# A change to a kernel

A Trainium2 kernel in raw Bass. Each change is traced through the code before it is run; then its result is given, and at the end why.

## The inputs

From the reference program:

~~~python
D_MODEL = 1024
BATCH = 1
SEQ = 256
DEPTH = 2
CTX_LEN = 256
GRID_W = 64
N_MOD = 9
D_FF = 2816
NORM_EPS = 1e-6
RWKV_HEAD = 64
D_RWKV = 3 * D_MODEL // 4
RWKV_HEADS = D_RWKV // RWKV_HEAD
DECAY_RANK = 64
ICLR_RANK = 64
GATE_RANK = 128
DECAY_SCALE = 0.606531
GN_EPS = 64e-5
D_FOURIER = D_MODEL // 4
FOURIER_GROUPS = 4
FOURIER_GROUP = D_FOURIER // FOURIER_GROUPS
D_A_IN = 3 * D_RWKV + DECAY_RANK + ICLR_RANK + GATE_RANK
D_EVEN_IN = D_A_IN + D_FOURIER
D_MIX_EVEN = D_RWKV + D_FOURIER
D_CONV = 3 * D_MODEL // 4
CONV_WIDTH = 31
POOL_WIDTHS = (2, 4, 8, 16)
D_POOL = D_MODEL // 4
POOL_GROUP = D_POOL // len(POOL_WIDTHS)
D_ODD_IN = 2 * D_CONV + D_POOL
D_MIX_ODD = D_CONV + D_POOL
DN_ALPHA = (2.0 * DEPTH) ** 0.25
DN_BETA = (8.0 * DEPTH) ** -0.25
LN_EPS = 1e-5
RG_WIDTH = D_MODEL
RG_BLOCKS = 16
RG_BLOCK = RG_WIDTH // RG_BLOCKS
CONV_W = 4
RG_C = 8.0
GLA_HEADS = 4
GLA_DK = (D_MODEL // 2) // GLA_HEADS
GLA_DV = D_MODEL // GLA_HEADS
GLA_RANK = 16
MLA_V = 128
def setup_inputs(seed=0):
    out = dict(first_inputs(seed))
    for name, value in second_inputs(seed + 1).items():
        if name != "x":
            out[name + "_2"] = value
    return out
def setup_inputs(seed=0):
    import zlib
    import numpy as np
    out = dict(_drawn_inputs(seed))
    spreads = {}
    factors = {'ctx': 3.627,
     'c_ctx': 5.616,
     'e_k_k': 6.907,
     'e_gn_w': 6.038,
     'e_gn_b': 8.0,
     'o_conv_b': 8.0,
     'o_cnorm_g': 4.989,
     'o_pool_scale': 3.985,
     'mod_b_2': 4.684,
     'conv_b_2': 8.0,
     'rg_ba_2': 31.733,
     'rg_bx_2': 8.0,
     'gla_wa2_2': 3.402,
     'gla_ba_2': 8.0,
     'gla_norm_g_2': 8.0,
     'q_norm_g_2': 8.0,
     'kv_norm_g_2': 8.0}
    for name, (base, spread) in spreads.items():
        noise = np.random.default_rng([zlib.crc32(name.encode()), seed]).standard_normal(out[name].shape)
        drawn = base * np.exp(spread * noise) if base else spread * noise
        out[name] = __import__('jax').numpy.asarray(drawn.astype(out[name].dtype))
    for name, factor in factors.items():
        out[name] = (out[name] * factor).astype(out[name].dtype)
    return out
~~~

## The kernel

This version passes the check below. Parts that the changes do not touch are left out, as marked.

~~~python
from contextlib import ExitStack
import numpy as np
import concourse.bass as bass
from concourse import mybir
ALU = mybir.AluOpType
ACT = mybir.ActivationFunctionType
AX = mybir.AxisListType
F32 = mybir.dt.float32
I32 = mybir.dt.int32
P = 128
D = 1024
DT = D // P
S = 256
# ... lines 14 to 23 left out
HD = 64
# ... lines 25 to 43 left out
def constant_table():
    parts, at, n = [], {}, 0
    def add(name, a):
        nonlocal n
        full = np.zeros((P, a.shape[1]), np.float32)
        full[:a.shape[0]] = a
        parts.append(full)
        at[name] = (n, a.shape[1])
        n += a.shape[1]
    add("ident", np.eye(P))
# ... lines 54 to 56 left out
    a = 2 * np.pi * np.outer(np.arange(HD), np.arange(HD)) / HD
    four_c = np.concatenate([np.kron(np.eye(2), np.cos(a)), np.kron(np.eye(2), np.sin(a))], 1) / np.sqrt(S * HD)
    b = 2 * np.pi * (np.outer(np.arange(S), np.arange(S)) % S) / S
    four_n = np.concatenate([np.cos(b)[:P], np.cos(b)[P:], -np.sin(b)[:P], -np.sin(b)[P:]], 1)
# ... lines 61 to 68 left out
    i = np.arange(HD)
# ... lines 70 to 72 left out
    for name, sign, pick in (("strict", 1.0, lambda u: u), ("incl", 1.0, lambda u: u | eye), ("nincl", -1.0, lambda u: u | eye),
                             ("nblk", -1.0, lambda u: u & blk), ("noff", -1.0, lambda u: u & ~blk),
                             ("mblk", -1.0, lambda u: u.T & blk)):
        both = np.concatenate([pick(u) for u in up], 1)
        add(name, np.concatenate([both, both], 0) * sign)
    add("eye64", np.concatenate([np.eye(HD)] * 2, 0))
    reset = np.ones((P, S))
    reset[:, ::HD] = 0.0
    add("reset", reset)
    h = HD // 2
    rot = np.zeros((HD, HD))
    rot[np.arange(h) + h, np.arange(h)] = -1.0
    rot[np.arange(h), np.arange(h) + h] = 1.0
    add("rot", rot)
# ... lines 87 to 94 stand in the diff
    add("eps", np.tile(np.array([[1e-6, 64e-5, 1e-5 / ALPHA ** 2, 1e-5, 1.0, 0.0, np.pi / 2]]), (P, 1)))
    at["resident"] = (0, n)
    add("four_n", four_n)
    add("four_c", four_c)
    add("pool", np.concatenate(pool, 1))
    return np.concatenate(parts, 1).astype(np.float32), at
class Events:
# ... lines 102 to 106 left out
    def after(self, chunk, name):
        return self.first[chunk] + self.names[chunk].index(name) + 1
class Chain:
    def __init__(self, eng, sem):
        self.eng, self.sem, self.n = eng, sem, 0
# ... lines 112 to 118 left out
def build(nc, t, out, table_at, stop=None):
    stop = STOP if stop is None else stop
    with ExitStack() as ctx:
        def sb(name, shape, dt=F32):
            return ctx.enter_context(nc.sbuf_tensor(name, shape, dt))
        def sem(name):
            return ctx.enter_context(nc.semaphore(name))
        ncols = table_at["resident"][1]
        CT = sb("CT", [P, ncols])
        VEC = sb("VEC", [P, VEC_ROWS])
        X = sb("X", [P, 2, DT, S])
        Y = sb("Y", [P, DT, 2 * S])
        ARENA = sb("ARENA", [P, AR])
        W = [sb(f"W{i}", [P, SLOT]) for i in range(2)]
        ADAW = sb("ADAW", [P, 2, GROUP, D])
        CB = sb("CB", [P, 2, D])
        JUNK = sb("JUNK", [P, D])
        SIL = sb("SIL", [P, 2, 2 * S])
        RS = sb("RS", [P, 2 * S])
        MOD = sb("MOD", [P, 5, NMOD * DT])
        GS = sb("GS", [P, 2, DT])
        HG = sb("HG", [P, 2, DT])
        SC = sb("SC", [P, 2, DT])
        PSF = ctx.enter_context(nc.psum_tensor("PS", [P, 8 * 512], F32))
        PS = [PSF[:, 512 * i:512 * (i + 1)] for i in range(8)]
# ... lines 144 to 153 left out
        PIECES = 4
        def tab(name):
            a, n = table_at[name]
            return CT[:, a:a + n]
# ... lines 158 to 160 left out
        ident, ones = tab("ident"), tab("ones")
        eps = {e: tab("eps")[:, k:k + 1] for k, e in enumerate(("rms", "gn", "ln", "rms2", "one", "zero", "halfpi"))}
# ... lines 163 to 173 left out
        s_mm = sem("dense_tile_done")
        s_ev = sem("dense_tile_read")
# ... lines 176 to 219 left out
        def wide(c, kt, cols=2 * P):
            return wslot(c)[:, 0:kt * cols].rearrange("p (k n) -> p k n", k=kt)
# ... lines 222 to 242 left out
        YO, FO = X[:, 1, 0:RT], X[:, 1, RT:DT]
        MU = sb("MU", [P, 2, 20])
        OKA = sb("OKA", [P, RT])
        WC = sb("WC", [P, 2, RT, 2])
# ... lines 247 to 267 left out
        def qs(t):
            return slice(TQ * t, TQ * (t + 1))
        def half(g):
            return slice(g * HD, (g + 1) * HD)
        def bank(t, s, g=0):
# ... lines 273 to 282 left out
        def flat(t, s, g=0):
            return bank(t, s, g)[:, 0:TQ * P]
        def part(buf, t):
# ... lines 286 to 329 left out
        FRONT = [([18, 6, 7], [8, 9, 10, 11, 12, 13], [14, 15, 16, 17]),
# ... lines 331 to 383 left out
        def proj_pe(pe, mm, sec, rhs):
            idx = sec["t0"]
            for j, (src, tiles) in enumerate(sec["chunks"]):
                c = sec["w0"] + j
                pe.wait_ge(s_w[c % 2], 32 * (c // 2 + 1))
                kt, n_ = src.shape[1], src.shape[2]
                for q in tiles:
# ... lines 391 to 393 left out
                    for k in range(kt):
                        last = mm(PS[idx % 4][0:m_, 0:S], wide(c, kt, n_)[:, k, q * P:q * P + m_], x(k),
                                  start=(k == 0), stop=(k == kt - 1))
                    last.then_inc(s_mm, 1)
                    idx += 1
        def rwkv_scan_pe(pe, mm, seq):
            lat = seq == 1
            def products(t, s, turn, *pairs):
                for q in range(TQ * t, TQ * (t + 1)):
                    o = slice((q % TQ) * HD, (q % TQ + 1) * HD)
                    for k, (left, right) in enumerate(pairs):
                        for f in range(2):
                            c = slice(q * P + f * HD, q * P + (f + 1) * HD)
                            for g in range(2):
                                x = left(g, f, q) if callable(left) else left[half(g), c]
                                y = right(g, f, q) if callable(right) else right[half(g), c]
                                to = bank(t, s, g)[half(f), o] if turn else bank(t, s, f)[half(g), o]
                                last = mm(to, x, y, start=(k == 0), stop=(k == len(pairs) - 1))
                return last
            def keys(n, which):
# ... lines 414 to 416 left out
            def beside(t, s, left, n):
                for q in range(TQ * t, TQ * (t + 1)):
                    for d in range(2):
                        for g in range(2):
                            c = q * P + d * HD
                            o = (q % TQ) * P
                            if lat:
                                last = mm(bank(t, s, d)[half(g), o:o + P], left[half(g), c:c + HD], kr4(n)[half(g), q, :, d],
                                          start=True, stop=True)
                            else:
                                last = mm(bank(t, s, d)[half(g), o:o + HD], left[half(g), c:c + HD],
                                          kr4(n)[half(g), q, 0, d], start=True, stop=True)
                return last
            def first_b(t, n):
                pe.wait_ge(s_po[t], e_pool.after(n, "KBH"))
                for q in range(TQ * t, TQ * (t + 1)):
                    for d in range(2):
                        for g in range(2):
                            c = q * P + d * HD
                            o = (q % TQ) * P + d * HD
                            last = mm(bank(t, 1)[half(g), o:o + HD], kr4(n)[half(g), q, 0, d], BH[half(g), c:c + HD],
# ... lines 438 to 442 left out
            def turned(t, s, g, src):
                for q in range(TQ * t, TQ * (t + 1)):
                    last = nc.tensor.transpose(bank(t, s, g)[:, (q % TQ) * P:(q % TQ + 1) * P], src[:, q * P:(q + 1) * P],
                                               ident)
                return last
# ... lines 448 to 453 left out
            for n in range(n0, n0 + CH):
# ... lines 455 to 488 left out
                for t in range(NT):
# ... lines 490 to 492 left out
                    turned(t, 1, 0, KH)
                    turned(t, 1, 1, BH).then_inc(s_pp[t], 1)
                for t in range(NT):
# ... lines 496 to 500 left out
                    turned(t, 1, 0, VC).then_inc(s_pp[t], 1)
# ... lines 502 to 504 left out
                for t in range(NT):
                    pe.wait_ge(s_vd[t], e_dve.after(n, "TI"))
                    pe.wait_ge(s_va[t], e_act.after(n, "VT"))
                    products(t, 0, True, (keys(n, 0), MST), (AK, VT0)).then_inc(s_pp[t], 1)
# ... lines 509 to 515 left out
                for t in range(NT):
# ... lines 517 to 520 left out
                    if lat:
                        pe.wait_ge(s_vd[t], e_dve.after(n, "UU0"))
                        products(t, 0, False, (MST, keys(n, 1)), (VT0, ARK), (UU0, ARB[n % 2])).then_inc(s_pp[t], 1)
        def spread(mm, banks, done):
            for g, b in enumerate(banks):
# ... lines 526 to 528 left out
                last.then_inc(done, 1)
        def rwkv_pe(pe, mm, ph):
            m = mixers["rwkv"]
            pe.wait_ge(s_y, ph[2])
            for seq in range(2):
# ... lines 534 to 536 left out
                order = first + middle + last
# ... lines 538 to 579 left out
            for g in range(3):
                mm(PS[g][:, :], tab("half"), YO[:, 2 * g:2 * g + 2, :], start=True, stop=True).then_inc(s_pm, 1)
            pe.wait_ge(s_post, 3)
            for g in range(3):
                mm(PS[3 + g][:, :], tab("half"), PT1[:, 2 * g:2 * g + 2, :], start=True, stop=True).then_inc(s_pm, 1)
# ... lines 585 to 616 left out
        def rwkv_scan_act(act, A, seq):
            def exps(t, n):
                for d in range(2):
                    c = n % CH if d == 0 else CH - 1 - n % CH
                    ex, inc = (0, 1) if d == 0 else (1, 0)
                    end = inc + (HD - 1 if d == 0 else 0)
                    a = c * (HD + 1)
                    qf = Q_[d][:, qs(t)].rearrange("p m c e -> p m (c e)")
                    A(kr4(n)[:, qs(t), 0, d], qf[:, :, a + ex:a + ex + HD], ACT.Exp)
                    if seq == 1:
                        A(kr4(n)[:, qs(t), 1, d], qf[:, :, a + inc:a + inc + HD], ACT.Exp)
                    ins = A(WC[:, n % 2, qs(t), d], qf[:, :, a + end], ACT.Exp)
                ins.then_inc(s_ex[t], 1)
# ... lines 630 to 643 left out
            for n in range(n0, n0 + CH):
# ... lines 645 to 663 left out
                for t in range(NT):
                    act.wait_ge(s_pp[t], e_pe.after(n, "KBT"))
                    A(part(KHT, t), flat(t, 1, 0), ACT.Copy)
                    A(part(BHT, t), flat(t, 1, 1), ACT.Copy, scale=-1.0).then_inc(s_va[t], 1)
# ... lines 668 to 687 left out
        def rwkv_act(act, A, link, ph):
# ... lines 689 to 692 left out
            for seq in range(2):
# ... lines 694 to 696 left out
                def tile(f):
# ... lines 698 to 700 left out
                    if f >= 20:
                        A(U_[:, f - 20], ps, ACT.Copy).then_inc(s_ev, 1)
# ... lines 703 to 706 left out
                    A(target(f), ps, ACT.Copy, scale=MU[:, 0, f:f + 1]).then_inc(s_ev, 1)
                def up(i):
# ... lines 709 to 713 left out
                    A(SG[:, i % 2], PS[idx % 4][:, 0:S], ACT.Sigmoid, bias=vec("e_w0", i)).then_inc(s_ev, 1)
                    act.wait_ge(s_mm, idx + 2)
                    A(KA[d][:, q], PS[(idx + 1) % 4][:, 0:S], ACT.Sigmoid, bias=vec("e_a0", i)).then_inc(s_ev, 1)
# ... lines 717 to 745 left out
            A(CN, PS[3][0:2 * RT, 0:S], ACT.Sqrt, bias=eps["gn"][0:2 * RT], scale=1.0 / HD).then_inc(s_pa, 1)
            for tt in range(2):
                act.wait_ge(s_pm, 11 + tt)
                A(F1[:, tt], PS[1 + tt][:, :].rearrange("p (a b) -> p a b", a=2), ACT.Copy).then_inc(s_pa, 1)
            act.wait_ge(s_pm, 16)
            A(FO, PS[1][:, :].rearrange("p (a b) -> p a b", a=2), ACT.Copy).then_inc(s_pa, 1)
# ... lines 752 to 848 left out
        def rwkv_keys_pool(pool, seq):
# ... lines 850 to 852 left out
            order = [f for of in FRONT[seq] for f in of if f < 20]
            for i in range(2 * RT):
                d, q = divmod(i, RT)
                pool.wait_ge(s_ev, at["up", i] + 2)
                pool.wait_ge(s_shift, before + order.index(6 + q) + 2)
# ... lines 858 to 862 left out
        def rwkv_scan_pool(pool, seq):
# ... lines 864 to 868 left out
            def keys(t, n):
# ... lines 870 to 915 left out
        def rwkv_dve(dve, V, link, ph):
# ... lines 917 to 927 left out
            for seq in range(2):
# ... lines 929 to 963 left out
                for i, f in enumerate(last):
                    tile(f)
                    if i == 0:
                        dve.wait_ge(s_nr, seq + 1)
                        link(V.tensor_scalar(CN, CN, 1e-12, None, ALU.max))
                        V.reciprocal(CN, CN).then_inc(s_cn, 1)
# ... lines 970 to 991 left out
            V.reciprocal(CN, CN).then_inc(s_cn, 1)
# ... lines 993 to 1055 left out
        def conv_phases(layer):
# ... lines 1057 to 1087 left out
            def act1(act, A, link):
                def diagonals(f):
                    if f >= 3:
                        act.wait_ge(s_cp, f - 2)
                    for k in range(PTAPS):
                        last = A(DIAG[:, f % 3, k], ident, ACT.Copy, scale=vec("o_conv_w", CT_ * (VTAPS + k) + f))
                    last.then_inc(s_dg, 1)
                act.wait_ge(s_ev, sec["t0"])
                for f in range(3):
                    diagonals(f)
                for i in range(14):
# ... lines 1099 to 1101 left out
                    if i >= 12:
                        ins = A(PQ[:, i - 12], ps, ACT.Copy)
                    elif i % 4 < 2:
                        ins = A(UP[:, f, PAD:PAD + S], ps, ACT.Copy)
# ... lines 1106 to 1109 left out
                for par in range(2):
                    q = QM.rearrange("p t (g two c) -> p t g two c", g=2, two=2)
                    ins = A(q[:, :, :, par], PS[6 + par][:, 0:S].rearrange("p (t g c) -> p t g c", t=2, g=2), ACT.Copy)
                ins.then_inc(s_cz, 1)
                diagonals(3)
                act.wait_ge(s_cq, 2)
                for g in range(2):
                    ins = A(ZC[:, 6 + g], PS[5][:, g * S:(g + 1) * S], ACT.Copy, scale=vec("o_pool_scale", g))
                ins.then_inc(s_cz, 1)
                for f in range(4, CT_):
                    diagonals(f)
# ... lines 1121 to 1146 left out
            for i in range(3):
                two = slice(2 * i, 2 * i + 2)
# ... lines 1149 to 1174 left out
            def dve2(dve, V, link):
                dve.wait_ge(s_rs, n_rs)
                link(V.reciprocal(RS[:, 0:S], RS[:, 0:S]))
# ... lines 1178 to 1193 left out
        VTOK = X[:, 1].rearrange("p a b -> p (a b)").rearrange("p (t n) -> p t n", t=2)
        AF = ADAW[:, :, :, :].rearrange("p a b c -> p (a b c)")
        def spare(first, *shape):
            a = AF[:, first:first + int(np.prod(shape))]
            names = "abcd"[:len(shape)]
            return a.rearrange(f"p ({' '.join(names)}) -> p {' '.join(names)}", **dict(zip(names, shape)))
        RGW = spare(0, 2, DT, HD)
        WA2 = spare(1024, 512)
        QD, KI, KE = spare(1536, 4, S), spare(2560, 4, S), spare(3584, 4, S)
        KET = spare(4608, 2, 512)
        ZA = spare(5632, S)
        BC, DX = spare(6144, 4, S), spare(7168, 4, S)
        SCO = spare(7168, 4, 4, HD)
        RR = region(12312, [4, S])
        SPL = sb("SPL", [P, 5, DT])
        DEC = sb("DEC", [P, 4, 4])
# ... lines 1210 to 1239 left out
        def gla_phases(layer):
# ... lines 1241 to 1245 left out
            def pe(pe, mm):
# ... lines 1247 to 1257 left out
                for f in range(DT):
                    for g in range(2):
                        pe.wait_ge(s_ev, idx - 3)
                        for b in range(2):
                            h = slice(b * HD, (b + 1) * HD)
# ... lines 1263 to 1281 left out
                for h in range(4):
                    for c in range(4):
                        tok = slice(c * HD, (c + 1) * HD)
# ... lines 1285 to 1289 left out
                for tt in range(2):
                    for h in range(4):
                        last = nc.tensor.transpose(PS[idx % 4][:, h * P:(h + 1) * P], KE[:, h, tt * P:(tt + 1) * P],
                                                   ident)
# ... lines 1294 to 1296 left out
                for h in range(4):
                    for par in range(2):
                        pe.wait_ge(s_ev, idx - 3)
                        r = slice(par * HD, (par + 1) * HD)
# ... lines 1301 to 1306 left out
                for h in range(4):
                    for q in range(2):
                        pe.wait_ge(s_ev, idx - 3)
                        v = slice(h * S + q * P, h * S + (q + 1) * P)
# ... lines 1311 to 1330 left out
            def act(act, A, link):
                act.wait_ge(s_xr, n_sp)
                A(SPL[:, 1], SPL[:, 0], ACT.Exp, scale=-1.0).then_inc(s_ga, 1)
                act.wait_ge(s_ga, e_done)
                A(SPL[:, 2], SPL[:, 1], ACT.Ln, bias=eps["one"]).then_inc(s_ga, 1)
                idx = m["p1"]["t0"]
                for i in range(17):
                    act.wait_ge(s_mm, idx + 1)
                    b = PS[idx % 4][:, 0:S]
                    if i < 8:
                        A(XAP[:, i, 3:S + 3], b, ACT.Copy).then_inc(s_ev, 1)
                    elif i == 8:
                        A(ZA[0:16], b[0:16], ACT.Copy).then_inc(s_ev, 1)
                    elif i < 13:
                        A(QG[:, i - 9], b, ACT.Copy, scale=P ** -0.5).then_inc(s_ev, 1)
                    else:
                        A(KG[:, i - 13], b, ACT.Copy).then_inc(s_ev, 1)
                    idx += 1
                for h in range(4):
                    act.wait_ge(s_mm, idx + 1)
                    A(LA[:, h], PS[idx % 4][:, 0:S], ACT.Identity, bias=vec("gla_ba_2", h)).then_inc(s_ev, 1)
                    idx += 1
                for f in range(DT):
                    for g, (dst, name) in enumerate(((AR_, "rg_ba_2"), (AI, "rg_bx_2"))):
                        act.wait_ge(s_mm, idx + 1)
                        A(dst[:, f], PS[idx % 4][:, 0:S], ACT.Sigmoid, bias=vec(name, f)).then_inc(s_ev, 1)
                        idx += 1
                for i in range(24):
                    act.wait_ge(s_mm, idx + 1)
                    b = PS[idx % 4][:, 0:S]
                    if i < 8:
                        j, tt = i // 2, i % 2
                        A(VTOK[:, tt, j * S:(j + 1) * S], b, ACT.Copy).then_inc(s_ev, 1)
# ... lines 1364 to 1368 left out
                    if i == 0:
# ... lines 1370 to 1372 left out
                        A(DX, DX, ACT.Exp, scale=-1.0).then_inc(s_ga, 1)
                        act.wait_ge(s_ga, 4)
                        A(DX, DX, ACT.Ln, bias=eps["one"]).then_inc(s_ga, 1)
                    elif i == 2:
# ... lines 1377 to 1379 left out
                        A(AR_, AR_, ACT.Exp).then_inc(s_ga, 1)
# ... lines 1381 to 1383 left out
                    elif i == 7:
                        act.wait_ge(s_xr, n_be)
                        A(QD, BC, ACT.Exp)
                        A(KI, BC, ACT.Exp, scale=-1.0)
                        A(KE, DX, ACT.Exp).then_inc(s_ga, 1)
                        bc = BC.rearrange("p h (c e) -> p h c e", c=4)
                        A(DEC[:, :, :], bc[:, :, :, HD - 1], ACT.Exp).then_inc(s_ga, 1)
# ... lines 1391 to 1393 left out
                for g in range(2):
                    act.wait_ge(s_mm, idx + 1)
                    A(RR[:, 2 * g:2 * g + 2], PS[idx % 4][:, :].rearrange("p (a b) -> p a b", a=2), ACT.Sqrt,
                      bias=eps["rms2"], scale=1.0 / S).then_inc(s_ev, 1)
                    idx += 1
            def dve(dve, V, link):
# ... lines 1400 to 1408 left out
                link(V.reciprocal(SPL[:, 3], SPL[:, 3]))
# ... lines 1410 to 1435 left out
                link(V.reciprocal(YH, YH))
                say(V.scalar_tensor_tensor(TH, TH, 2.0, YH, ALU.mult, ALU.mult), n_th)
                for h in range(4):
                    ins = V.tensor_tensor_scan(BC[:, h], tab("reset"), LA[:, h], 0.0, ALU.mult, ALU.add)
# ... lines 1440 to 1461 left out
                for par in range(2):
                    r = slice(par * HD, (par + 1) * HD)
                    for h in range(4):
                        ins = V.scalar_tensor_tensor(sv[r, h, :, par], pv[r, h], 3.0e38,
                                                     tab("incl")[r, 0:HD].unsqueeze(1).to_broadcast([HD, 2, HD]), ALU.min,
# ... lines 1467 to 1487 left out
                link(V.reciprocal(RR, RR))
# ... lines 1489 to 1498 left out
        NH = 8
        CQ = region(0, [3, S])
        QN = region(768, [NH, S])
        KN = region(2816, [NH, S])
        QP = region(4864, [NH, S])
        QR = region(6912, [NH, S])
        KP = region(8960, [S])
        KPR = region(9216, [S])
        COS, SIN = region(9472, [S]), region(9728, [S])
# ... lines 1508 to 1524 stand in the diff
            m = dict(p1=proj([(w[:, :, 0:256], [0, 1]), (w[:, :, 256:448], [0, 1])]))
            m["nrm"] = count["t"]
            count["t"] += 2
            m["up"] = proj([(t["w_q_up_2"][0].rearrange("(k p) n -> p k n", p=P), list(range(16))),
                            (t["w_kv_up_2"][0].rearrange("(k p) n -> p k n", p=P), list(range(12)))])
            m["rot"] = count["t"]
            m["att"] = m["rot"] + 5
            count["t"] = m["att"] + 3 * NH
            wo = t["odd_w_out_2"][0].rearrange("(k p) n -> p k n", p=P)
            m["pout"] = proj([(wo[:, :, 256 * j:256 * (j + 1)], [0, 1]) for j in range(4)])
            m["t1"] = count["t"]
            def first(sp):
                sp.dma_start(POSI[:, :], t["positions_2"][0:1, :].to_broadcast([HD, S])).then_inc(s_pos, 16)
            m["p1"]["first"] = first
            m["phases"] = mla_phases
            return m
        def mla_phases(layer):
# ... lines 1542 to 1547 stand in the diff
                idx = m["nrm"]
                pe.wait_ge(s_ma, 1)
                pe.wait_ge(s_ev, idx)
                for g, tiles in enumerate(((0, 1), (2,))):
                    for q in tiles:
                        last = mm(PS[idx % 4][:, 0:S], ones, SQM[:, q], start=(q == tiles[0]), stop=(q == tiles[-1]))
                    last.then_inc(s_mm, 1)
# ... lines 1555 to 1562 left out
                for part, (off, m_) in enumerate(((0, P), (P, HD))):
                    for h in range(NH):
# ... lines 1565 to 1572 left out
                wk = wide(c, 1, 2048)[:, 0].rearrange("p (h two n) -> p h two n", h=NH, two=2)
                for h in range(NH):
# ... lines 1575 to 1584 left out
                for g in range(4):
                    pe.wait_ge(s_ev, idx - 3)
                    mm(PS[idx % 4][0:HD, :], tab("rot")[0:HD], QP[0:HD, 2 * g:2 * g + 2], start=True, stop=True)\
                        .then_inc(s_mm, 1)
                    idx += 1
                pe.wait_ge(s_ev, idx - 3)
                mm(PS[idx % 4][0:HD, 0:S], tab("rot")[0:HD], KP[0:HD], start=True, stop=True).then_inc(s_mm, 1)
                idx += 1
# ... lines 1593 to 1627 stand in the diff
                idx = m["p1"]["t0"]
                for i in range(4):
                    act.wait_ge(s_mm, idx + 1)
                    if i < 3:
                        A(CQ[:, i], PS[idx % 4][:, 0:S], ACT.Copy).then_inc(s_ev, 1)
                    else:
                        A(KP[0:HD], PS[idx % 4][0:HD, 0:S], ACT.Copy).then_inc(s_ev, 1)
# ... lines 1635 to 1637 left out
                for g in range(2):
                    act.wait_ge(s_mm, idx + 1)
                    A(ANG[:, g], PS[idx % 4][:, 0:S], ACT.Sqrt, bias=eps["rms2"], scale=1.0 / (256, 128)[g])\
                        .then_inc(s_ev, 1)
                    idx += 1
                for i in range(16):
                    act.wait_ge(s_mm, idx + 1)
                    if i < 8:
                        A(QN[:, i], PS[idx % 4][:, 0:S], ACT.Copy, scale=192 ** -0.5).then_inc(s_ev, 1)
                    else:
                        A(QP[0:HD, i - 8], PS[idx % 4][0:HD, 0:S], ACT.Copy, scale=192 ** -0.5).then_inc(s_ev, 1)
                    idx += 1
                for i in range(12):
                    act.wait_ge(s_mm, idx + 1)
                    if i < 8:
                        A(KN[:, i], PS[idx % 4][:, 0:S], ACT.Copy).then_inc(s_ev, 1)
                    else:
                        i -= 8
                        A(VM[:, i // 2, (i % 2) * 512:(i % 2 + 1) * 512], PS[idx % 4][:, :], ACT.Copy)\
                            .then_inc(s_ev, 1)
                    idx += 1
# ... lines 1659 to 1671 stand in the diff
                    dve.wait_ge(s_xr, k)
                dve.wait_ge(s_pos, 16)
                h64 = slice(0, HD)
                link(V.tensor_copy(SIN[h64], POSI[:, :]))
                link(V.tensor_scalar(SIN[h64], SIN[h64], tab("freq")[h64], None, ALU.mult))
                link(V.tensor_scalar(COS[h64], SIN[h64], 1.0 / TWO_PI, 12582912.0, ALU.mult, ALU.add))
# ... lines 1678 to 1686 left out
                link(V.reciprocal(ANG[:, 0:2], ANG[:, 0:2]))
# ... lines 1688 to 1697 left out
                    idx += 1
                dve.wait_ge(s_mm, idx + 1)
                V.tensor_tensor(KPR[h64], PS[idx % 4][h64, 0:S], SIN[h64], ALU.mult).then_inc(s_ev, 1)
                idx += 1
                dve.wait_ge(s_ev, idx)
                link(V.tensor_tensor(QP[h64], QP[h64], COS[h64].unsqueeze(1).to_broadcast([HD, NH, S]), ALU.mult))
# ... lines 1704 to 1738 stand in the diff
        few = [1, 0, 1, 1, 0, 1, 0, 1, 1, 0, 1] + [1] * 4
        F = [ffn(f1[0], d1[0], 2 * S, [2, 1, 1, 2, 1, 1, 2, 1, 1, 1, 1] + [3, 2, 2, 2], 0, 2, 0.5)]
        mixers["rwkv"] = rwkv_plan()
        F += [ffn(f2[0], d2[0], S, [1, 1, 0, 1, 1, 0, 1, 1, 0, 1, 1] + [1] * 4, 0, 8, 0.5),
              ffn(f1[1], d1[1], S, few, 1, 2, 0.5)]
        mixers["conv"] = conv_plan()
# ... lines 1745 to 1759 left out
        def add(kind, *args):
            phases.append((kind, *args))
# ... lines 1762 to 1764 left out
        def sum_squares(T, scale, e, centred=False):
            seqs = T // S
            for i in range(PIECES):
                ks = slice(DT // PIECES * i, DT // PIECES * (i + 1))
                add("squares", [X[:, s, ks] for s in range(seqs)], [SQ[:, ks, s * S:(s + 1) * S] for s in range(seqs)],
# ... lines 1770 to 1835 left out
        def _(sp):
            sp.dma_start(X[:, :, :, :].rearrange("p s k n -> p (s k n)"), t["xT"]).then_inc(s_x, 16)
# ... lines 1838 to 1848 left out
            def load_down(sec, j, u):
                c = sec["w0"] + PAIRS + u
                for g in range(2):
                    ks = slice(g * PAIRS, (g + 1) * PAIRS)
                    sp.dma_start(wide(c, FT)[:, ks], sec["down"][:, ks, bass.ds(j * (2 * P), 2 * P)])\
                      .then_inc(s_w[c % 2], 16)
            for sec in plan:
# ... lines 1856 to 1871 left out
                else:
                    if "first" in sec:
                        sec["first"](sp)
                    for j, (src, tiles) in enumerate(sec["chunks"]):
                        c = sec["w0"] + j
                        free(c)
                        kt, n = src.shape[1], src.shape[2]
                        ns = slice(0, n)
                        halves = [(slice(0, kt // 2), ns), (slice(kt // 2, kt), ns)] if kt > 1 else \
                            [(slice(0, 1), slice(0, n // 2)), (slice(0, 1), slice(n // 2, n))]
                        for ks, cs in halves:
                            sp.dma_start(wide(c, kt, n)[:, ks, cs], src[:, ks, cs]).then_inc(s_w[c % 2], 16)
# ... lines 1884 to 1887 left out
            for i in range(PIECES):
                ks = slice(DT // PIECES * i, DT // PIECES * (i + 1))
                sp.wait_ge(s_xr, n_final - PIECES + 1 + i)
                sp.dma_start(out[:, ks.start * S:ks.stop * S], X[:, 0, ks].rearrange("p k n -> p (k n)")).then_inc(s_out, 16)
# ... lines 1892 to 1910 left out
        def _(pe):
# ... lines 1912 to 1924 left out
            def ffn(sec, n_y):
                T, w0, t0, per = sec["T"], sec["w0"], sec["t0"], sec["per"]
                def unit(u, dyn):
# ... lines 1928 to 1930 left out
                    for q in range(2):
                        for g in range(2):
                            idx = t0 + per * u + (2 * q + g if per == 4 else q)
                            bank = PS[idx % 4]
                            if per == 4 or g == 0:
                                wait_bank(idx, None if dyn is None else dyn * per)
                            o = bank[:, :] if per == 4 else bank[:, g * S:(g + 1) * S]
# ... lines 1938 to 1961 left out
            def total(T, src, kt, n_sq, n_rs):
                if n_rs:
                    pe.wait_ge(s_rs, n_rs)
                for k in range(kt):
                    if k % (kt // len(n_sq)) == 0:
                        pe.wait_ge(s_sq, n_sq[k // (kt // len(n_sq))])
                    last = mm(NORM_PS[:, 0:T], ones, src[:, k, 0:T], start=(k == 0), stop=(k == kt - 1))
# ... lines 1969 to 1974 left out
            for ph in phases:
# ... lines 1976 to 1983 left out
                elif ph[0] == "xsum":
                    pe.wait_ge(s_rs, ph[2])
                    for k in range(DT):
                        for q, v in ph[1][k]:
                            pe.wait_ge(q, v)
                        last = mm(NORM_PS[:, 0:S], ones, X[:, 0, k], start=(k == 0), stop=(k == DT - 1))
# ... lines 1990 to 1996 left out
        def _(act):
            A = nc.scalar.activation
            link = Chain(act, s_act)
            def ffn(sec):
                T, t0, per, k0 = sec["T"], sec["t0"], sec["per"], sec["silu0"]
                def gate(f, u, dyn):
# ... lines 2003 to 2009 left out
                    bank = idx if dyn is None else idx + per
                    A(SIL[:, u % 2, 0:T], PS[bank % 4][:, 0:T], ACT.Silu).then_inc(s_silu, 1)
# ... lines 2012 to 2016 left out
            def squares(src, dst, n_wait, kt=DT):
# ... lines 2018 to 2022 left out
            def root(T, scale, e, n, n_y, n_x):
# ... lines 2024 to 2028 left out
                A(RS[:, 0:T], NORM_PS[:, 0:T], ACT.Sqrt, bias=eps[e], scale=scale).then_inc(s_rs, 1)
# ... lines 2030 to 2058 left out
        def _(dve):
            V = nc.vector
            link = Chain(dve, s_dve)
            def ada(g):
                layer, tile = ADA_GROUPS[g]
                dve.wait_ge(s_adaw[g % 2], 16 * (g // 2 + 1))
                for i in range(GROUP):
                    w = ADAW[:, g % 2, i]
                    if layer == 0:
# ... lines 2068 to 2070 left out
                        V.scalar_tensor_tensor(JUNK[:, :], w, 1.0, CB[:, 1], ALU.mult, ALU.mult,
                                               accum_out=MOD[:, 4, tile + i:tile + i + 1]).then_inc(s_junk, 1)
                    ins = V.scalar_tensor_tensor(w, w, 1.0, CB[:, 1 if layer > 1 else 0], ALU.mult, ALU.mult,
                                                 accum_out=MOD[:, layer, tile + i:tile + i + 1])
                ins.then_inc(s_acc, 1)
                if g + 1 in LAYER_GROUPS:
                    dve.wait_ge(s_acc, g + 1)
                    a = PRE_TILES if layer == 0 else 0
                    for m in (0, 4) if layer == 0 else (layer,):
                        link(V.tensor_tensor(MOD[:, m, a:MT], MOD[:, m, a:MT], bias(layer)[:, a:MT], ALU.add))
            def bias(layer):
                return vec("ada_b", MT * layer, MT) if layer < 2 else vec("mod_b_2", MT * (layer - 2), MT)
            def first_mods():
                per = PRE_TILES // PRE
                for c in range(PRE):
# ... lines 2086 to 2088 left out
                    V.tensor_tensor(MOD[:, 4, a:a + per], pv[:, 1], bias(0)[:, a:a + per], ALU.add)
                    V.tensor_tensor(MOD[:, 0, a:a + per], pv[:, 0], bias(0)[:, a:a + per], ALU.add).then_inc(s_ev, 1)
# ... lines 2091 to 2098 left out
            def ffn(sec):
                T, t0, per, k0 = sec["T"], sec["t0"], sec["per"], sec["silu0"]
                done = [sec["group0"]]
                def rows(slot):
                    for _ in range(slot):
                        ada(done[0])
                        done[0] += 1
# ... lines 2106 to 2123 left out
                for u in range(4):
                    rows(sec["groups"][PAIRS + u])
                    for q in range(2):
# ... lines 2127 to 2129 left out
                        for s in range(T // S):
                            ins = V.scalar_tensor_tensor(X[:, s, n], PS[idx % 4][:, s * S:(s + 1) * S], HG[:, s, n:n + 1],
                                                         X[:, s, n], ALU.mult, ALU.add)
                        ins.then_inc(s_ev, 1)
                dve.wait_ge(s_ev, sec["t1"])
            def rms(layer, k, T, n_rs, g, n_y):
                seqs = T // S
                first = n_y == PIECES
                kt = DT // PIECES
# ... lines 2139 to 2142 left out
                def normed(i):
                    for s in range(seqs):
                        link(V.tensor_tensor(Y[:, i:i + kt, s * S:(s + 1) * S], X[:, s, i:i + kt],
                                             RS[:, s * S:(s + 1) * S].unsqueeze(1).to_broadcast([P, kt, S]),
                                             ALU.mult))
                def modulated(i):
                    for s, m in ((0, layer), (1, 4))[:seqs]:
                        for j in range(i, i + kt):
# ... lines 2151 to 2157 left out
                link(V.reciprocal(RS[:, 0:T], RS[:, 0:T]))
                if first:
                    for i in range(0, DT, kt):
# ... lines 2161 to 2188 left out
            def center(n_ns, n_x):
                dve.wait_ge(s_ns, n_ns)
                link(V.tensor_scalar(RS[:, 0:S], NORM_PS[:, 0:S], 1.0 / D, None, ALU.mult))
                kt = DT // PIECES
# ... lines 2193 to 2197 left out
            def layer_norm(n_rs, at, n_x, then, n_y):
# ... lines 2199 to 2202 left out
                kt = DT // PIECES
# ... lines 2204 to 2251 left out
    both = np.stack([np.asarray(inputs[name]).reshape(S, DT, P) for name in ("x", "ctx")])
# ... lines 2253 to 2267 left out
~~~

## The check

Each version is built for the chip and then run in the instruction-level simulator with its race detector on. The run must end, and the outputs must be finite and agree with the reference within bounds. A version can fail by a data race, a semaphore race, a deadlock, NaN or inf, wrong values, a read of memory that it has not written, or a refusal by the build. The simulator fills memory that was never written with NaN and refuses most reads of bytes that still belong to an earlier tile.

## Change 1, to the kernel above

~~~diff
--- before.py
+++ after.py
@@ -87,8 +87,7 @@
     f = (np.float32(10000.0) ** (-np.arange(h, dtype=np.float32) / np.float32(h))).astype(np.float32)
     add("freq", np.concatenate([f, f])[:, None])
     q = np.arange(P)
-    add("causal", np.concatenate([(np.arange(S)[None] > q[:, None]) * -3.0e38,
-                                  (np.arange(S)[None] > q[:, None] + P) * -3.0e38], 1))
+    add("causal", (np.arange(P)[None] > q[:, None]) * -1.0e30)
     head = (np.arange(RT * P) // HD)[:, None] == np.arange(2 * RT)[None, :]
     add("heads", head.reshape(RT, P, 2 * RT).transpose(1, 0, 2).reshape(P, RT * 2 * RT))
     add("spread", head.T)
@@ -1508,17 +1507,18 @@
         ANG = region(9984, [3, S])
         VM = region(10752, [2, NH * P])
         ZM = region(12800, [NH, S])
-        SCR = spare(512, 2, 2, S)
-        PEX = spare(1536, 2, 2, S)
-        PTR = spare(2560, 2, 2, S)
+        SEEN = [slice(0, P), slice(P, P + S)]
+        PEX = spare(512, 3, P + S)
+        SDIAG = spare(1664, 2, 2, P)
+        PTR = spare(2176, 2, P + S)
         SQM = spare(3584, 3, S)
-        MXS = sb("MXS", [P, 2, 6])
+        MXS = sb("MXS", [P, 3, 6])
         POSI = sb("POSI", [HD, S], I32)
         s_pos = sem("positions_loaded")
         s_ma = sem("mla_scalar_step")
         s_mp = sem("softmax_max_ready")
         s_me = sem("softmax_exp_ready")
-        s_mn = sem("softmax_scaled")
+        s_mn = sem("softmax_diagonals_ready")
         s_mt = sem("probabilities_copied")
         def mla_plan():
             w = t["odd_w_in_2"][0].rearrange("(k p) n -> p k n", p=P)
@@ -1542,6 +1542,12 @@
             m = mixers["mla"]
             n_y = n["y"]
             n_ang, n_lat, n_rope = [bump("x") for _ in range(3)]
+            order = ["s0", "s1"]
+            for h in range(NH):
+                order += [f"s{h + 2}"] * (h + 2 < NH) + [f"t{h}"] + [f"v{h - 1}"] * (h > 0)
+            order += [f"v{NH - 1}"]
+            def done(what, h):
+                return m["att"] + order.index(f"{what}{h}") + 1
             def pe(pe, mm):
                 pe.wait_ge(s_y, n_y)
                 proj_pe(pe, mm, m["p1"], lambda i: lambda k: Y[:, k, 0:S])
@@ -1593,35 +1599,42 @@
                 pe.wait_ge(s_xr, n_rope)
                 pe.wait_ge(s_ev, idx)
                 def scores(h):
-                    o = idx0 + 3 * h
-                    bank = PS[h % 2]
+                    if h >= 3:
+                        pe.wait_ge(s_me, 2 * (h - 2))
+                    bank = PS[h % 3]
                     for qt in range(2):
                         q = slice(qt * P, (qt + 1) * P)
-                        mm(bank[:, qt * S:(qt + 1) * S], QN[:, h, q], KN[:, h], start=True, stop=False)
-                        last = mm(bank[:, qt * S:(qt + 1) * S], QP[0:HD, h, q], KP[0:HD], start=False, stop=True)
+                        keys = slice(0, (qt + 1) * P)
+                        mm(bank[:, SEEN[qt]], QN[:, h, q], KN[:, h, keys], start=True, stop=False)
+                        mm(bank[:, SEEN[qt]], QP[0:HD, h, q], KP[0:HD, keys], start=False, stop=False)
+                        last = mm(bank[:, 2 * qt * P:(2 * qt + 1) * P], ident, tab("causal"), start=False, stop=True)
                     last.then_inc(s_mm, 1)
-                idx0 = idx
+                def turned(h):
+                    pe.wait_ge(s_mn, h + 1)
+                    if h >= 2:
+                        pe.wait_ge(s_mt, h - 1)
+                    bank = PS[3 + h % 2]
+                    for part in range(3):
+                        o = slice(part * P, (part + 1) * P)
+                        last = mm(bank[:, o], PEX[:, h % 3, o], SDIAG[:, h % 2, min(part, 1)], start=True, stop=True)
+                    last.then_inc(s_mm, 1)
                 def values(h):
-                    pe.wait_ge(s_mn, h + 1)
-                    for kt in range(2):
-                        for qt in range(2):
-                            last = nc.tensor.transpose(PS[2][:, kt * S + qt * P:kt * S + (qt + 1) * P],
-                                                       PEX[:, h % 2, qt, kt * P:(kt + 1) * P], ident)
-                    last.then_inc(s_mm, 1)
                     pe.wait_ge(s_mt, h + 1)
-                    for kt in range(2):
-                        last = mm(PS[3][:, 0:S], VM[:, kt, h * P:(h + 1) * P], PTR[:, h % 2, kt], start=(kt == 0),
-                                  stop=(kt == 1))
-                    last.then_inc(s_mm, 1)
+                    if h >= 2:
+                        pe.wait_ge(s_ev, m["att"] + 3 * (h - 1))
+                    bank = PS[6 + h % 2]
+                    mm(bank[:, 0:S], VM[:, 0, h * P:(h + 1) * P], PTR[:, h % 2, 0:S], start=True, stop=False)
+                    mm(bank[:, P:S], VM[:, 1, h * P:(h + 1) * P], PTR[:, h % 2, S:S + P], start=False, stop=True)\
+                        .then_inc(s_mm, 1)
                 scores(0)
+                scores(1)
                 for h in range(NH):
-                    if h + 1 < NH:
-                        if h >= 1:
-                            pe.wait_ge(s_mp, 2 * h)
-                        scores(h + 1)
+                    if h + 2 < NH:
+                        scores(h + 2)
+                    turned(h)
                     if h:
-                        pe.wait_ge(s_ev, idx0 + 3 * h)
-                    values(h)
+                        values(h - 1)
+                values(NH - 1)
                 pe.wait_ge(s_ev, m["pout"]["t0"])
                 proj_pe(pe, mm, m["pout"], lambda i: lambda k: ZM[:, k])
             def act(act, A, link):
@@ -1659,13 +1672,23 @@
                 act.wait_ge(s_xr, n_ang)
                 A(COS[0:HD], COS[0:HD], ACT.Sin)
                 A(SIN[0:HD], SIN[0:HD], ACT.Sin).then_inc(s_ma, 1)
-                for h in range(NH):
+                def exps(h):
                     for qt in range(2):
                         act.wait_ge(s_mp, 2 * h + qt + 1)
-                        if h >= 2:
-                            act.wait_ge(s_ev, m["att"] + 3 * (h - 1))
-                        A(PEX[:, h % 2, qt], SCR[:, h % 2, qt], ACT.Exp, bias=MXS[:, h % 2, qt:qt + 1],
-                          accum_out=MXS[:, h % 2, 2 + qt:3 + qt]).then_inc(s_me, 1)
+                        if h >= 3 and qt == 0:
+                            act.wait_ge(s_mm, done("t", h - 3))
+                        A(PEX[:, h % 3, SEEN[qt]], PS[h % 3][:, SEEN[qt]], ACT.Exp, bias=MXS[:, h % 3, qt:qt + 1],
+                          accum_out=MXS[:, h % 3, 2 + qt:3 + qt]).then_inc(s_me, 1)
+                exps(0)
+                exps(1)
+                for h in range(NH):
+                    if h + 2 < NH:
+                        exps(h + 2)
+                    if h:
+                        act.wait_ge(s_mm, done("v", h - 1))
+                        A(ZM[:, h - 1], PS[6 + (h - 1) % 2][:, 0:S], ACT.Copy).then_inc(s_ev, 3)
+                act.wait_ge(s_mm, done("v", NH - 1))
+                A(ZM[:, NH - 1], PS[6 + (NH - 1) % 2][:, 0:S], ACT.Copy).then_inc(s_ev, 3)
             def dve(dve, V, link):
                 def say(ins, k):
                     ins.then_inc(s_xr, 1)
@@ -1704,35 +1727,33 @@
                 link(V.tensor_tensor(QP[h64], QP[h64], QR[h64], ALU.add))
                 link(V.tensor_tensor(KP[h64], KP[h64], COS[h64], ALU.mult))
                 say(V.tensor_tensor(KP[h64], KP[h64], KPR[h64], ALU.add), n_rope)
-                def soft(h):
-                    dve.wait_ge(s_mm, idx + (1 if h == 0 else 3 * h - 1))
+                def maxima(h):
+                    dve.wait_ge(s_mm, done("s", h))
+                    if h >= 3:
+                        dve.wait_ge(s_mn, h - 2)
                     for qt in range(2):
-                        if h >= 2:
-                            dve.wait_ge(s_me, 2 * (h - 2) + qt + 1)
-                        link(V.tensor_tensor(SCR[:, h % 2, qt], PS[h % 2][:, qt * S:(qt + 1) * S], tab("causal")[:, qt * S:(qt + 1) * S], ALU.add))
-                        V.tensor_reduce(MXS[:, h % 2, qt:qt + 1], SCR[:, h % 2, qt], AX.X, ALU.max, negate=True)\
+                        V.tensor_reduce(MXS[:, h % 3, qt:qt + 1], PS[h % 3][:, SEEN[qt]], AX.X, ALU.max, negate=True)\
                             .then_inc(s_mp, 1)
-                        dve.wait_ge(s_mp, 2 * h + qt + 1)
-                def rest(h):
+                def diagonals(h):
                     dve.wait_ge(s_me, 2 * h + 2)
-                    link(V.reciprocal(MXS[:, h % 2, 4:6], MXS[:, h % 2, 2:4]))
+                    link(V.reciprocal(MXS[:, h % 3, 4:6], MXS[:, h % 3, 2:4]))
+                    if h >= 2:
+                        dve.wait_ge(s_mm, done("t", h - 2))
                     for qt in range(2):
-                        ins = V.tensor_scalar(PEX[:, h % 2, qt], PEX[:, h % 2, qt], MXS[:, h % 2, 4 + qt:5 + qt], None,
-                                              ALU.mult)
+                        ins = V.tensor_scalar(SDIAG[:, h % 2, qt], ident, MXS[:, h % 3, 4 + qt:5 + qt], None, ALU.mult)
                     ins.then_inc(s_mn, 1)
-                def out_(h):
-                    seen = idx + 1 + 3 * h + (1 if h + 1 < NH else 0)
-                    dve.wait_ge(s_mm, seen + 1)
-                    V.tensor_copy(PTR[:, h % 2], PS[2][:, :].rearrange("p (a b) -> p a b", a=2)).then_inc(s_mt, 1)
-                    dve.wait_ge(s_mm, seen + 2)
-                    V.tensor_copy(ZM[:, h], PS[3][:, 0:S]).then_inc(s_ev, 3)
-                    dve.wait_ge(s_ev, idx + 3 * (h + 1))
-                soft(0)
+                def copied(h):
+                    dve.wait_ge(s_mm, done("t", h))
+                    if h >= 2:
+                        dve.wait_ge(s_mm, done("v", h - 2))
+                    V.tensor_copy(PTR[:, h % 2], PS[3 + h % 2][:, 0:P + S]).then_inc(s_mt, 1)
+                maxima(0)
+                maxima(1)
                 for h in range(NH):
-                    rest(h)
-                    if h + 1 < NH:
-                        soft(h + 1)
-                    out_(h)
+                    diagonals(h)
+                    if h + 2 < NH:
+                        maxima(h + 2)
+                    copied(h)
                 proj_add(dve, V, m["pout"])
             add("do", pe, act, dve)
         mixers = {}
~~~

### Trace

**Step 1. Hunks in order.**
- Table: `causal` shrinks from 512 to 128 columns, with value -1.0e30.
- Buffers: `SCR` goes. `PEX` becomes `spare(512, 3, P + S)`, `SDIAG` is new, `PTR` becomes `[2, 384]`, and `MXS` becomes `[P, 3, 6]`. `s_mn` keeps its place under a new label.
- `order` and `done` compute `s_mm` targets.
- PE: `scores` on banks 0 to 2, `turned` on banks 3 and 4, `values` on banks 6 and 7.
- ACT: `exps` reads PSUM directly. ACT also copies `ZM` and increments `s_ev` by 3.
- DVE: `maxima`, `diagonals` and `copied` replace `soft`, `rest` and `out_`.

**Step 2. Space.** `PEX` takes 3*384 = 1152 words, 512 to 1664. `SDIAG` takes 512, up to 2176. `PTR` takes 768, up to 2944. `SQM` starts at 3584, so nothing overlaps. `MXS` grows by 24 bytes per partition while `CT` loses 384 columns, so total space falls.

**Step 3. Scores arithmetic.** For qt=0, keys 0:128 go to columns 0:128 and the mask goes to 0:128. For qt=1, keys 0:256 go to columns 128:384 and the mask to `2*qt*P:(2*qt+1)*P` = 256:384, which holds keys 128:256. Local column > local row is the right causal test in both diagonal blocks. `ident.T @ causal` gives the mask with rows as queries. Could the second `start=True` spoil the first group? It clears written-bits over the whole bank, but the qt=0 group has already issued its three products, and only bits are cleared. The qt=1 products then run with bits set on 128:384, and the mask adds on 256:384. The last product's `stop=True` covers only half the range. The Trainium skill's PSUM page says that flag has no observable effect. -1.0e30 stays finite, and Exp of it gives 0.

**Step 4. Transposition and scaling.** `mm(bank[:, o], PEX[.., o], SDIAG[..])` gives out[k, q] = PEX[q, k] * r[q]. Part 0 is (keys 0, queries 0). Part 1 is (keys 0, queries 1), and part 2 is (keys 1, queries 1). `min(part, 1)` selects diagonals 0, 1, 1. `PTR[0:256]` is therefore key tile 0 for all queries, and `PTR[256:384]` is key tile 1 for queries 128:256. `values` writes columns 0:256 with `start=True`, then adds `VM[:, 1]` on 128:256. The omitted block, late keys for early queries, is zero by causality. The values match. All operands of each product lie in SBUF, at most 256 output columns go to one bank, and contraction is over 128 partitions.

**Step 5. Counts on `s_mm`.** `order` is s0 s1 s2 t0 s3 t1 v0 s4 t2 v1 and so on to s7 t5 v4, t6 v5, t7 v6, v7: 24 names. PE issues `scores(0)`, `scores(1)`, then `scores(h+2)`, `turned(h)`, `values(h-1)`, and last `values(7)`, one increment each, in the same order. The plan reserves `3 * NH` = 24. `s_ev` rises 8*3 = 24 on ACT, reaching `m["pout"]["t0"]`. PE begins the section only after `pe.wait_ge(s_ev, idx)`, so earlier DVE increments precede all of ACT's. The output projection waits for the total, so later increments follow them.

**Step 6. PSUM reuse.** `scores(3)` takes bank 0 after `s_me >= 2`, when both exps of head 0 are complete. Each had waited for its maximum, so DVE's reads are complete too. `scores(7)` needs 10, the end of head 4, which also used bank 1. `turned(2)` takes bank 3 after `s_mt >= 1`; `turned(7)` needs 6, the copy of head 5. `values(2)` takes bank 6 after `s_ev >= att+3`, the copy of head 0; `values(7)` needs att+18, head 5. Banks 0 to 3 start free by `pe.wait_ge(s_ev, idx)`. Earlier users of banks 4, 6 and 7 are partly in lines left out; the printed ones are previous phases that precede `s_y`.

**Step 7. SBUF reuse.** `exps(3)` overwrites `PEX[:, 0]` after `done("t", 0)`. `SDIAG[:, 0]` is rewritten in `diagonals(2)` after `done("t", 0)`. `copied(2)` rewrites `PTR[:, 0]` after `done("v", 0)`.

`MXS` needs four checks. `maxima(3)` writes columns 0:2 of slot 0. DVE has by then passed `s_me >= 4` in `diagonals(1)`, so head 0's bias reads are over. `exps(3)` overwrites sums 2:4. It waits for `s_mp`, raised after `dve.wait_ge(s_mn, 1)`, which follows `diagonals(0)`. The reciprocal of head 3 overwrites 4:6 under the same wait. Within `diagonals`, `link` orders the reciprocal before the scalar reads, as its chained use elsewhere shows; its body is left out.

**Step 8. Unwritten reads.** `PEX` columns 0:128 and 128:384 are both written before `s_me` reaches 2h+2, and `turned` waits through `s_mn`. The reduces read exactly the `SEEN` columns. Columns 384:512 of the score banks are never read. `PTR` is copied at its full 384 columns from three written parts.

**Step 9. Deadlock.** First trips: maxima 0 and 1, then e0 and e1. PE runs s2 freely, and t0 waits for `diagonals(0)`, which needs e0. s3 needs e0 only. DVE's `maxima(2)` needs s2 and `copied(0)` needs t0, both already issuable. `exps(3)` needs `maxima(3)` and t0; then ACT's copy of head 0 needs v0, which needs `copied(0)`.

Middle: s5 needs `s_me >= 6`, which is e2, and e2 comes before ACT's first copy. t3 needs `diagonals(3)`, which needs e3; ACT reaches e3 before waiting for v0. At the end, v7 needs `s_ev >= att+18`, ACT's copy of head 5 at trip 6, which waits only for v5. No cycle closes.

**Step 10. Two readers of one bank.** `maxima(h)` issues two reduces with an increment each and no wait between them. After the first, ACT's qt=0 Exp may read columns 0:128 of `PS[h % 3]` while DVE's second reduce reads 128:384 of that bank. The PSUM page of the Trainium skill counts ScalarE and VectorE reads of one bank and quadrant at the same time as a collision, even at disjoint columns. This overlap is real and unordered: the only link is `s_mp >= 2h+1`. As a memory race it has no writer and no shared byte, so it changes nothing in a byte-ordered model. It fails only if the detector treats read against read as a bank conflict, and no printed line settles that. It stays the one open danger.

**Step 11. The table and the output side.** The only printed uses of `tab("causal")` are those replaced. `CT` is sized from `table_at`, so later offsets follow. `ZM` is now written by ACT, and PE reads it after `s_ev` reaches `pout`'s t0, which only the last ACT copy can complete.

**Step 12. Weighing.** Values, counts, reuse and progress all close. The riskiest new access is the ACT Exp of `PS[h % 3]` beside DVE's second reduce. Its columns are disjoint by `SEEN`, and both are reads; PE's rewrite is held by `pe.wait_ge(s_me, 2 * (h - 2))`. The forecast is a pass, with a bank conflict the main alternative.

Verdict before the run: it passes the check (chance of passing: 62 in 100).

### Result

The version failed with a data race.

~~~text
PsumBankConflict: PSUM bank conflict (core 0): Activation READ(PS) and the earlier DVE READ(PS) both use PSUM bank 0, partitions 0-31, and nothing orders them: the earlier instruction is DVE instruction #1611 and engine Activation is only synchronized with DVE instructions through #1610.
Prior Instruction I-15471 : DVE TensorReduce out=[dt.float32@MXS_set+1:[[18, 128], [1, 1]]] in=[dt.float32@PS_set+128:[[4096, 128], [1, 256]]] op=AluOpType.max axis=AxisListType.X negate=True  update:S[softmax_max_ready]++1
Current Instruction I-12473 : ACT Activation wait:S[softmax_max_ready]>=1 out=[dt.float32@ADAW_set+512:[[8192, 128], [1, 128]], dt.float32@MXS_set+2:[[18, 128], [1, 1]]] in=[dt.float32@PS_set:[[4096, 128], [1, 128]], dt.float32@MXS_set:[[18, 128], [1, 1]], 1, 0] func=ActivationFunctionType.Exp  update:S[softmax_exp_ready]++1
~~~

## Trying a fix

Step 10 found this fault. The `TensorReduce` of `PS_set+128` is its second reduce, #1611; ACT's Exp waits only for `softmax_max_ready` >= 1, hence #1610. Each head's first Exp must wait for both its reduces, 2h+2. No other printed bank has this unordered pair.

~~~diff
--- before.py
+++ after.py
@@ -1675,5 +1675,5 @@
                 def exps(h):
                     for qt in range(2):
-                        act.wait_ge(s_mp, 2 * h + qt + 1)
+                        act.wait_ge(s_mp, 2 * h + 2)
                         if h >= 3 and qt == 0:
                             act.wait_ge(s_mm, done("t", h - 3))
~~~

Both reduces of head h now finish before either Exp reads bank `h % 3`, and `scores(h + 3)` still waits for both Exps. `maxima(h)` depends on no Exp of its own head, so the longer wait closes no cycle. No count or space changes. The remaining risk is a fault later in the section that this one hid, such as an earlier user of banks 4, 6 or 7 in left-out lines; a pass is likely. Chance of passing: 86 in 100.

The patched version passed the check.

The run confirms that the longer wait removes the reported conflict and that no fault behind it fails the check; the patched version was not run on a chip. The patch cures the fault: both reduces of a head now precede both its Exps. It gives up only the overlap of the first Exp with the second reduce, which was the conflict itself. The wait now stands twice per head with one value; once before the loop would do.

## Why change 1 failed

The rule that decides is the bank rule, stated in the message and on the PSUM page of the Trainium skill: two engines on one bank and quadrant need an order, reads against reads included. Before the change DVE alone read the score banks, into `SCR`, and ACT read SBUF.

The fault can also give wrong results on a chip. The page measured ScalarE-read with VectorE-read raising `PSUM_COLLISION`, status 1004, with colliding readers mostly getting wrong data. Whether these two reads overlap in time on a chip was not tested.

The trace in hindsight. Step 10 found the exact pair and then left it undecided: "It fails only if the detector treats read against read as a bank conflict, and no printed line settles that." The PSUM page, which the step itself cited, counts reads against reads. Nothing printed supported weighing the pair by a byte-ordered model.

Step 6 is correct that both maxima precede the rewrite by PE, but it asked only about PE against the readers, never ACT against DVE. Step 3 says the late `start=True` spoils nothing, which holds because the first group was complete. The counts in step 5 recount correctly: 24 names, and `s_ev` rises by 24. The patched version keeps all of these and passes. Step 12 ranked the fault as the main alternative, yet forecast a pass.

To carry over. When a change brings a second engine to a PSUM bank and quadrant, as here where ACT's read moved from an SBUF copy to the bank that DVE reads, check that every access by one engine is ordered against every access by the other, reads against reads and disjoint columns included.
